# A change to a kernel

A Trainium2 kernel in raw Bass. Each change is traced through the code before it is run; then its result is given, and at the end why.

## The inputs

From the reference program:

~~~python
D_MODEL = 1024
BATCH = 1
SEQ = 1024
DEPTH = 1
DEC_BATCH = 8
DEC_SEQ = 4
PAST_LEN = 512
PAGE_SIZE = 128
HEAD_DIM = 64
A_HEADS = 8
A_WIDTH = A_HEADS * HEAD_DIM
CHUNK = 128
B_HEADS = 8
B_KV_HEADS = 4
B_WIDTH = B_HEADS * HEAD_DIM
KV_WIDTH = B_KV_HEADS * HEAD_DIM
MIX_WIDTH = A_WIDTH + B_WIDTH
IDX_HEADS = 4
IDX_DIM = 64
TOPK_MAX = 256
Q_BLOCK = 128
ROPE_THETA = 500000.0
ROT_DIM = HEAD_DIM // 4
ATTN_SCALE = HEAD_DIM ** -0.5
N_GROUPS = 4
EXPERTS_PER_GROUP = 8
N_EXPERTS = N_GROUPS * EXPERTS_PER_GROUP
TOP_K_EXPERTS = 2
D_EXPERT = 512
DEEPNORM_ALPHA = (2.0 * DEPTH) ** 0.25
DEEPNORM_BETA = (8.0 * DEPTH) ** -0.25
LN_EPS = 1e-5
S_AU = A_WIDTH
S_AV = S_AU + A_WIDTH
S_Q = S_AV + B_WIDTH
S_K = S_Q + KV_WIDTH
S_V = S_K + KV_WIDTH
S_QI = S_V + IDX_HEADS * IDX_DIM
S_KI = S_QI + IDX_DIM
IN_WIDTH = S_KI + IDX_HEADS
IN_SPLITS = (S_AU, S_AV, S_Q, S_K, S_V, S_QI, S_KI)
kernel_name = 'hymba_gmlp_dsa_hmoe_step'
~~~

The reference program's inputs, by name, type and shape:

~~~text
x_prompt: float32 [1, 1024, 1024]
x_sample: float32 [8, 4, 1024]
cache_k: float32 [1, 40, 128, 4, 64]
cache_v: float32 [1, 40, 128, 4, 64]
cache_kidx: float32 [1, 40, 128, 64]
page_table: int32 [8, 4]
c_prompt: float32 [1, 1024]
c_sample: float32 [8, 1024]
w_ada: float32 [1, 1024, 6144]
b_ada: float32 [1, 6144]
w_in: float32 [1, 1024, 2372]
a_ln_g: float32 [1, 8, 64]
a_ln_b: float32 [1, 8, 64]
w_spatial: float32 [1, 8, 128, 128]
b_spatial: float32 [1, 8, 128]
w_out: float32 [1, 1024, 1024]
ln1_g: float32 [1, 1024]
ln1_b: float32 [1, 1024]
w_group_router: float32 [1, 1024, 4]
w_expert_router: float32 [1, 1024, 4, 8]
w_gate: float32 [1, 32, 1024, 512]
w_up: float32 [1, 32, 1024, 512]
w_down: float32 [1, 32, 512, 1024]
ln2_g: float32 [1, 1024]
ln2_b: float32 [1, 1024]
~~~

## The kernel

This version passes the check below. Parts that the changes do not touch are left out, as marked.

~~~python
from contextlib import ExitStack
import numpy as np
import concourse.bass as bass
from concourse import mybir
F32 = mybir.dt.float32
I32 = mybir.dt.int32
U32 = mybir.dt.uint32
ALU = mybir.AluOpType
ACT = mybir.ActivationFunctionType
AX = mybir.AxisListType.X
P = 128
D = 1024
DC = D // P
SEQ = 1024
SEQS, DSEQ = 8, 4
NS = SEQS * DSEQ
TILES = SEQ // P
TOK = SEQ + NS
HD = 64
AH = 8
QH, KVH, IH = 8, 4, 4
PAST, PAGE = 512, 128
NPG = PAST // PAGE
TOPK_P, TOPK_S = 256, (PAST + DSEQ) // 4
# ... lines 25 to 31 left out
NEG_MASK = -1.0e30
NEG_INADM = -3.0e38
NEG_TAKEN = -3.4e38
MAXEXTRA = (2 * TOK) // P
SLOTS = NE + MAXEXTRA
GROUPS = [("idx", 2048, 324), ("q", 1024, 512), ("kv", 1536, 512), ("au", 0, 512), ("av", 512, 512)]
# ... lines 38 to 42 left out
def constants():
# ... lines 44 to 50 left out
    own = (p[:, None] % NS // DSEQ == np.arange(SEQS)[None]).astype(np.float32)
# ... lines 52 to 84 left out
def step_kernel(nc, a, outs):
# ... lines 86 to 102 left out
    with ExitStack() as keep, ExitStack() as tail:
        def sb(ctx, name, shape, dt=F32):
            return ctx.enter_context(nc.sbuf_tensor(name, shape, dt))
        def sem(ctx, name):
            return ctx.enter_context(nc.semaphore(name))
        psum = keep.enter_context(nc.psum_tensor("psum", [P, 8 * 512], F32))
        bank = [psum[:, 512 * i:512 * (i + 1)] for i in range(8)]
# ... lines 110 to 113 left out
        def c(name, r=P):
            n, w = at[name]
            return consts[0][0:r, n:n + w] if n < early else consts[1][0:r, n - early:n - early + w]
        logit = sb(keep, "logit", [P, TILES + 1, NG + NE])
        q_nat = sb(tail, "q_nat", [P, TILES + 1, QH * HD])
        kT = sb(tail, "kT", [P, 2, TOK])
        kiT = sb(tail, "kiT", [HD, TOK])
        v_nat = sb(tail, "v_nat", [P, TILES + 1, KVH * HD])
        mixa = sb(tail, "mixa", [P, 4, TOK])
        bias_at = [P * (t * (t + 1) // 2 - 3) for t in range(TILES)]
        bias = sb(tail, "bias", [P, bias_at[TILES - 1] + P * TILES])
# ... lines 125 to 152 left out
        def search_count(dve, v, then, m):
            na, nb = (2 * m + 1) * P, (2 * m + 2) * P
            bound = float(nb - 2 * TOPK_P + 1)
            then(v.tensor_scalar(above[:, 0:na], score_of(2 * m), cand[:, 0:1], bound - (na - TOPK_P), ALU.is_lt, ALU.add,
                                 accum_out=under[:, 0:1]))
# ... lines 158 to 166 left out
        def search_count_act(act, s, m, i):
# ... lines 168 to 170 left out
            s.activation(near[:, 0:keys], bias[:, bias_at[b]:bias_at[b] + keys], ACT.Sign, bias=cand[:, 1:2], scale=-1.0,
                         accum_out=under[:, 1:2]).then_inc(s_under, 1)
# ... lines 173 to 197 left out
        with ExitStack() as ctx:
# ... lines 199 to 300 left out
            with nc.Block() as block:
                @block.sync
                def _(sp):
# ... lines 304 to 322 left out
                    for s in range(SEQS):
                        sp.dma_start(wsb4[s * DSEQ:(s + 1) * DSEQ, :, :],
                                     a["w_spatial"][0, :, 0:DSEQ, 0:DSEQ].rearrange("h t s -> t h s")).then_inc(s_sp, 16)
# ... lines 326 to 344 left out
                    for t in range(TILES + 1):
# ... lines 346 to 349 left out
                        if t == TILES - 1:
                            sp.wait_ge(s_h, TILES)
                            for i in range(SEQS):
                                sp.dma_start(shift1[i * DSEQ:(i + 1) * DSEQ, :],
                                             mod_dram[1 + i, 0:D].partition_broadcast(DSEQ)).then_inc(s_bc, 16)
                                sp.dma_start(scale1[i * DSEQ:(i + 1) * DSEQ, :],
                                             mod_dram[1 + i, D:2 * D].partition_broadcast(DSEQ)).then_inc(s_bc, 16)
# ... lines 357 to 359 left out
                        sp.dma_start(new_v[t], v_nat[0:r, t, :]).then_inc(s_stv, 16)
                    sp.wait_ge(s_ln, TILES + 1)
                    sp.dma_start(chunk_v, vg[0:NS, TILES % 2, :]).then_inc(s_stv, 16)
# ... lines 363 to 366 left out
                def _(pool):
                    g = nc.gpsimd
                    count = [0]
                    def then(ins):
                        count[0] += 1
                        ins.then_inc(poolc, 1)
                        pool.wait_ge(poolc, count[0])
                    pool.wait_ge(s_const, 16)
                    pool.wait_ge(s_sp, 16 * (2 + 2 * SEQS))
                    g.tensor_tensor(wsp, wsp, c("tril").unsqueeze(1).to_broadcast([P, AH, P]), ALU.mult).then_inc(s_tril, 1)
# ... lines 377 to 413 left out
                    for t in range(TILES + 1):
# ... lines 415 to 421 left out
                        rotate(k_nat[0:r, t % 2, :].rearrange("p (n d) -> p n d", d=HD), t, r, KVH).then_inc(s_rot, 1)
# ... lines 423 to 446 left out
                def _(pe):
                    def fill(key, parts):
                        n = TRN[key]
                        if n >= 2:
                            pe.wait_ge(s_tre, n - 1)
                        for i, (col, src) in enumerate(parts):
                            r, w = src.shape[0], src.shape[-1]
                            last = nc.tensor.transpose(bank[n % 2][0:w, col:col + r], src, c("ident", r)[:, 0:r])
                        last.then_inc(s_trf, 1)
# ... lines 456 to 478 left out
                    for kind, t, i in STEPS:
# ... lines 480 to 482 left out
                        elif kind == "group":
                            n = 5 * t + i
                            _, n0, w = GROUPS[i]
# ... lines 486 to 521 left out
                        elif kind == "aT":
                            pe.wait_ge(s_am, t + 1)
                            fill(("aT", t, 0), [(P * j, u[0:r, t % 2, j * P:(j + 1) * P]) for j in range(4)])
                @block.scalar
                def _(act):
                    s = nc.scalar
                    def empty(key, parts):
                        n = TRN[key]
                        act.wait_ge(s_trf, n + 1)
                        for dst, src in parts:
                            last = s.activation(dst, src(bank[n % 2]), ACT.Copy)
                        last.then_inc(s_tre, 1)
# ... lines 534 to 536 left out
                    s.activation(cT[:, :, :], bank[0][:, 0:16 * DC].rearrange("p (c n) -> p c n", n=16)[:, :, 0:1 + SEQS], ACT.Copy).then_inc(s_tre, 1)
                    for j in range(2):
                        empty(("sp", 0, j), [(wspT[:, 4 * j:4 * j + 4, :], lambda b: b[:, :].rearrange("p (h t) -> p h t", h=4))])
                    empty(("spbd", 0, 0), [(wsbdT[:, :, :], lambda b: b[0:NS, 0:AH * NS].rearrange("p (h t) -> p h t", h=AH))])
                    def h_steps(t):
# ... lines 542 to 544 left out
                        for j in range(2):
                            empty(("h", t, j), [(hT[:, t % 2, 4 * j:4 * j + 4, 0:r],
# ... lines 547 to 549 left out
                    for kind, t, i in STEPS:
# ... lines 551 to 553 left out
                        elif kind == "group":
# ... lines 555 to 557 left out
                            src = bank[2 + n % 3][0:r, 0:w]
                            if name == "idx":
# ... lines 560 to 562 left out
                                last = s.activation(idx_nat[0:r, t % 2, :], src, ACT.Copy)
                            elif name == "q":
                                last = s.activation(q_nat[0:r, t, :], src, ACT.Copy)
                            elif name == "kv":
                                s.activation(k_nat[0:r, t % 2, :], src[:, 0:256], ACT.Copy)
                                last = s.activation(v_nat[0:r, t, :], src[:, 256:512], ACT.Copy)
                            elif name == "au":
                                if t >= 2:
                                    act.wait_ge(s_trf, TRN[("aT", t - 2, 0)] + 1)
                                last = s.activation(u[0:r, t % 2, :], src, ACT.Gelu_apprx_tanh)
                            else:
                                if t >= 2:
                                    act.wait_ge(s_spm, t - 1)
                                last = s.activation(vg[0:r, t % 2, :], src, ACT.Gelu_apprx_tanh)
                            last.then_inc(s_ev, 1)
                        elif kind == "post":
                            tok = slice(t * P, t * P + r)
                            empty(("post", t, 0), [(kT[:, :, tok], lambda b: b[:, 0:2 * P].rearrange("p (j r) -> p j r", j=2)[:, :, 0:r]),
# ... lines 581 to 583 left out
                            dst = qiT[:, :, :] if t < TILES else qi_s[:, :, :]
                            empty(("post", t, 1), [(dst, lambda b: b[0:HD, :].rearrange("p (h r) -> p h r", h=IH)[:, :, 0:r])])
                        elif kind == "score":
# ... lines 587 to 593 left out
                        elif kind == "try":
                            search_count_act(act, s, t, i)
                        elif kind == "mix":
# ... lines 597 to 599 left out
                            s.activation(spat[0:r, :], bank[7][0:r, :], ACT.Copy).then_inc(s_spe, 1)
                        elif kind == "aT":
                            empty(("aT", t, 0), [(mixa[:, :, t * P:t * P + r],
                                                  lambda b: b[:, :].rearrange("p (j r) -> p j r", j=4)[:, :, 0:r])])
                @block.vector
                def _(dve):
                    v = nc.vector
                    count = [0]
                    def then(ins):
                        count[0] += 1
                        ins.then_inc(dvec, 1)
                        dve.wait_ge(dvec, count[0])
# ... lines 612 to 619 left out
                    for kind, t, i in STEPS:
# ... lines 621 to 631 left out
                        elif kind == "begin":
                            search_begin(dve, v, then, t)
                        elif kind == "try":
                            search_count(dve, v, then, t)
                            search_step(dve, v, then, t, i)
                        elif kind == "pick":
                            search_end(dve, v, then, t)
                            for k in range(2):
                                for part in range(PICK):
# ... lines 641 to 649 stand in the diff
            qz = sb(ctx, "qz", [P, 2, QH, P])
            qzT = sb(ctx, "qzT", [P, 2, QH, P])
            prob = sb(ctx, "prob", [P, 3, SEQ])
            pT = sb(ctx, "pT", [P, 2, TILES, P])
            o_nat = sb(ctx, "o_nat", [P, 2, QH * HD])
            mx = sb(ctx, "mx", [P, TILES * QH])
            nmx = sb(ctx, "nmx", [P, TILES * QH])
            den = sb(ctx, "den", [P, TILES * QH])
            rden = sb(ctx, "rden", [P, TILES * QH])
            zero = sb(ctx, "zero", [P, D])
            causal = sb(ctx, "causal", [P, 3 * P])
            ring = v_pg[:, :, :].rearrange("p (b t) n -> p b (t n)", b=2).rearrange("p b (c n) -> p b c n", c=DC)
            modrow = sb(ctx, "modrow", [1 + SEQS, 2, 512])
            b_ada_w = [sem(pages, f"b_ada_w{i}") for i in range(2)]
# ... lines 664 to 681 left out
            ITEMS = [(t, h) for t in range(TILES) for h in range(QH)]
# ... lines 683 to 699 left out
            for kind, m in ORDER:
                if kind == "q":
                    BTR += [("q", m, 0), ("q", m, 1)]
                elif kind == "oT":
                    BTR.append(("oT", m, 0))
                elif kind == "pT":
                    BTR += [("pT", m, i) for i in range(1 + ITEMS[m][0] // 4)]
            BTRN = {k: n for n, k in enumerate(BTR)}
            with nc.Block() as block:
                @block.sync
                def _(sp):
                    sp.dma_start(pt[:, :], a["page_table"].rearrange("b n -> (b n)").unsqueeze(0)).then_inc(c_pt, 16)
# ... lines 712 to 727 left out
                    with sp.Fori(0, SEQS * NPG) as i:
                        page = sp.value_load(pt[0:1, bass.ds(i, 1)], min_val=0, max_val=a["cache_k"].shape[1] - 1)
                        sp.dma_start(ki_pg[:, bass.ds(i, 1), :], a["cache_kidx"][0, bass.ds(page, 1), :, :].rearrange("n p d -> p n d")).then_inc(c_pg[0], 16)
                        sp.dma_start(k_pg[:, bass.ds(i, 1), :], a["cache_k"][0, bass.ds(page, 1), :, :, :].rearrange("n p h d -> p n (h d)")).then_inc(c_pg[1], 16)
                    for i in range(2):
                        sp.wait_ge(b_modst[i], 16 * 4)
                        sp.wait_ge(c_pg[i], 16 * SEQS * NPG)
# ... lines 735 to 740 left out
                def _(pool):
# ... lines 742 to 744 left out
                    for t in range(TILES):
                        if t >= 2:
                            pool.wait_ge(b_trf, BTRN[("q", t - 2, 1)] + 1)
                        dst = qz[:, t % 2, :, :].rearrange("p (j b i) w -> p j b i w", j=2, b=2)
                        src = q_nat[:, t, :].rearrange("p (j b i w) -> p j b i w", j=2, b=2, i=2)
                        for b in range(2):
                            g.tensor_copy(dst[:, :, b, :, b * HD:(b + 1) * HD], src[:, :, b, :, :]).then_inc(b_qz, 1)
# ... lines 752 to 754 left out
                def _(pe):
                    def fill(key, parts):
                        n = BTRN[key]
                        if n >= 2:
                            pe.wait_ge(b_tre[n % 2], n // 2)
                        for i, src in enumerate(parts):
                            last = nc.tensor.transpose(bank[n % 2][:, i * P:(i + 1) * P], src, c("ident"))
                        last.then_inc(b_trf, 1)
                    for kind, m in ORDER:
                        t, h = ITEMS[m] if kind in ("S", "pT", "pv") else (m, 0)
                        if kind == "q":
                            pe.wait_ge(b_qz, 2 * (t + 1))
                            for i in range(2):
                                fill(("q", t, i), [qz[:, t % 2, 4 * i + k, :] for k in range(4)])
                        elif kind == "S":
# ... lines 770 to 783 left out
                        elif kind == "pT":
                            pe.wait_ge(b_exp, m + 1)
                            for i in range(1 + t // 4):
                                fill(("pT", m, i), [prob[:, m % 3, k * P:(k + 1) * P] for k in range(4 * i, min(4 * i + 4, t + 1))])
                        elif kind == "pv":
# ... lines 789 to 795 left out
                            for k in range(t + 1):
                                last = nc.tensor.matmul(bank[6 + t % 2][:, h * HD:(h + 1) * HD], pT[:, m % 2, k, :],
                                                        v_nat[:, k, kv * HD:(kv + 1) * HD], start=(k == 0), stop=(k == t))
                            last.then_inc(b_pv, 1)
                        elif kind == "ada":
# ... lines 801 to 810 left out
                        else:
                            pe.wait_ge(b_o, t + 1)
                            fill(("oT", t, 0), [o_nat[:, t % 2, k * P:(k + 1) * P] for k in range(4)])
                @block.scalar
                def _(act):
                    s = nc.scalar
                    def empty(key, dst, w):
                        n = BTRN[key]
                        act.wait_ge(b_trf, n + 1)
                        s.activation(dst, bank[n % 2][:, 0:w], ACT.Copy).then_inc(b_tre[n % 2], 1)
                    for kind, m in ORDER:
                        if kind == "q":
                            if m >= 2:
                                act.wait_ge(b_s, QH * (m - 1))
                            for i in range(2):
                                empty(("q", m, i), qzT[:, m % 2, 4 * i:4 * i + 4, :], 512)
                        elif kind == "oT":
                            empty(("oT", m, 0), q_nat[:, m, :], 512)
                        elif kind == "pT":
# ... lines 830 to 832 left out
                            s.activation(prob[:, m % 3, 0:keys], prob[:, m % 3, 0:keys], ACT.Exp, bias=nmx[:, m:m + 1],
                                         scale=HD ** -0.5, accum_out=den[:, m:m + 1]).then_inc(b_exp, 1)
# ... lines 835 to 839 left out
                            empty(("pT", m, 0), pT[:, m % 2, 0:w // P, :], w)
                @block.vector
                def _(dve):
                    v = nc.vector
                    v.memset(causal[:, P:2 * P], 0.0).then_inc(b_causal, 1)
                    for k in (0, 2):
                        v.tensor_scalar(causal[:, k * P:(k + 1) * P], c("later"), NEG_MASK, None, ALU.mult).then_inc(b_causal, 1)
                    dve.wait_ge(b_causal, 3)
                    count = [0]
                    def then(ins):
                        count[0] += 1
                        ins.then_inc(b_dve, 1)
                        dve.wait_ge(b_dve, count[0])
                    search_begin(dve, v, then, 3)
                    for m in range(len(ITEMS) + 2):
                        if m < len(ITEMS):
# ... lines 856 to 861 left out
                            src = psum[:, 512 * (2 + 2 * (m % 2)):512 * (2 + 2 * (m % 2)) + keys]
                            v.tensor_tensor_reduce(out=prob[:, m % 3, 0:keys], in0=src, in1=(bias[:, bias_at[t]:bias_at[t] + keys] if t >= 2 else causal[:, t * P:t * P + keys]),
                                                   scale=1.0, scalar=NEG_TAKEN, op0=ALU.add, op1=ALU.max,
                                                   accum_out=mx[:, m:m + 1]).then_inc(b_add, 1)
# ... lines 866 to 873 left out
                        if m >= 2:
# ... lines 875 to 882 left out
                            if h == QH - 1:
                                e = slice(t * QH, (t + 1) * QH)
                                dve.wait_ge(b_exp, m - 1)
                                v.reciprocal(rden[:, e], den[:, e]).then_inc(b_rd, 1)
# ... lines 887 to 890 left out
                                v.tensor_tensor(o_nat[:, t % 2, :].rearrange("p (h d) -> p h d", h=QH),
                                                bank[6 + t % 2].rearrange("p (h d) -> p h d", h=QH),
                                                rden[:, e].unsqueeze(2).to_broadcast([P, QH, HD]), ALU.mult).then_inc(b_o, 1)
# ... lines 894 to 897 left out
                        elif m == LAST_TRY + 1:
                            search_step(dve, v, then, 3, SEARCH - 1)
                            search_end(dve, v, then, 3)
                        elif LAST_TRY + 2 <= m < LAST_TRY + 2 + 2 * PICK:
# ... lines 902 to 907 stand in the diff
            qsel = sb(ctx, "qsel", [P, 2, SEQS, P])
            isel = sb(ctx, "isel", [HD, SEQS, P])
            kipT = sb(ctx, "kipT", [HD, 2, PAST])
# ... lines 911 to 923 stand in the diff
            c_tre = sem(ctx, "c_tre")
            c_qk = sem(ctx, "c_qk")
# ... lines 926 to 938 stand in the diff
                def _(sp):
                    for i in range(2):
                        sp.wait_ge(b_ada_w[i], 32 * 4)
                    with sp.Fori(0, SEQS * NPG) as i:
                        page = sp.value_load(pt[0:1, bass.ds(i, 1)], min_val=0, max_val=a["cache_v"].shape[1] - 1)
                        sp.dma_start(v_pg[:, bass.ds(i, 1), :], a["cache_v"][0, bass.ds(page, 1), :, :, :].rearrange("n p h d -> p n (h d)")).then_inc(c_pg[2], 16)
                @block.gpsimd
                def _(pool):
# ... lines 947 to 949 left out
                    dst = qzs[:, :, :].rearrange("p (j b i) w -> p j b i w", j=2, b=2)
                    src = q_nat[0:NS, TILES, :].rearrange("p (j b i w) -> p j b i w", j=2, b=2, i=2)
                    for b in range(2):
                        g.tensor_copy(dst[:, :, b, :, b * HD:(b + 1) * HD], src[:, :, b, :, :]).then_inc(c_qz, 1)
                @block.tensor
                def _(pe):
                    def fill(key, parts, w=P):
                        n = CTRN[key]
                        if n >= 2:
                            pe.wait_ge(c_tre, n - 1)
                        for i, src in enumerate(parts):
                            r, m = src.shape
                            last = nc.tensor.transpose(bank[n % 2][0:m, i * r:(i + 1) * r], src, c("ident", r)[:, 0:r])
                        last.then_inc(c_trf, 1)
                    pe.wait_ge(c_qz, 3)
                    fill(("q", 0, 0), [qzs[:, h, :] for h in range(QH)])
                    for i in range(2):
                        pe.wait_ge(c_pg[i], 16 * SEQS * NPG)
                    for s in range(SEQS + 1):
                        if s < SEQS:
                            fill(("ki", s, 0), [ki_pg[:, NPG * s + k, :] for k in range(NPG)])
                            for j in range(2):
                                fill(("k", s, j), [k_pg[:, NPG * s + k, j * P:(j + 1) * P] for k in range(NPG)])
                        if s >= 1:
                            r = s - 1
                            pe.wait_ge(c_tre, CTRN[("k", r, 1)] + 1)
                            if r == 0:
                                pe.wait_ge(c_sel, IH + QH)
                            new = slice(SEQ + r * DSEQ, SEQ + (r + 1) * DSEQ)
                            f = dict(start=(r == 0), stop=(r == SEQS - 1))
                            nc.tensor.matmul(bank[2][:, :], isel[:, r, :], kipT[:, r % 2, :], **f)
                            nc.tensor.matmul(bank[3][:, 0:DSEQ], isel[:, r, :], kiT[:, new], **f)
                            for j in range(2):
                                nc.tensor.matmul(bank[4 + j][:, :], qsel[:, j, r, :], kpT[:, r % 2, j, :], **f)
                                last = nc.tensor.matmul(bank[6 + j][:, 0:DSEQ], qsel[:, j, r, :], kT[:, j, new], **f)
                            last.then_inc(c_qk, 1)
# ... lines 986 to 1007 stand in the diff
                    def empty(key, dst, src):
                        n = CTRN[key]
                        act.wait_ge(c_trf, n + 1)
                        s_.activation(dst, src(bank[n % 2]), ACT.Copy).then_inc(c_tre, 1)
                    empty(("q", 0, 0), qzsT[:, :, :], lambda b: b[:, 0:QH * NS].rearrange("p (h n) -> p h n", h=QH))
                    for s in range(SEQS):
                        if s >= 2:
                            act.wait_ge(c_qk, s - 1)
# ... lines 1016 to 1035 stand in the diff
                    count = [0]
                    def then(ins):
                        count[0] += 1
                        ins.then_inc(c_dve, 1)
                        dve.wait_ge(c_dve, count[0])
                    def cols(name, r):
                        return c(name, r).rearrange("p (s n) -> p s n", s=SEQS)
                    for h in range(IH):
                        v.tensor_tensor(isel[:, :, h * NS:(h + 1) * NS], qi_s[:, h:h + 1, :].to_broadcast([HD, SEQS, NS]),
                                        cols("seqcol", HD), ALU.mult).then_inc(c_sel, 1)
                        v.tensor_copy(wrow[h * NS:(h + 1) * NS, :], w_i[0:NS, TILES, h:h + 1]).then_inc(c_dve, 1)
                        count[0] += 1
                    dve.wait_ge(c_tre, 1)
                    for h in range(QH):
                        v.tensor_tensor(qsel[:, h // 4, :, (h % 4) * NS:(h % 4 + 1) * NS], qzsT[:, h:h + 1, :].to_broadcast([P, SEQS, NS]),
                                        cols("seqcol", P), ALU.mult).then_inc(c_sel, 1)
                    dve.wait_ge(c_dve, count[0])
                    dve.wait_ge(c_qk, SEQS)
                    v.tensor_scalar(relw[:, 0:PAST], bank[2], 0.0, wrow[:, 0:1], ALU.max, ALU.mult).then_inc(c_w, 1)
                    v.tensor_scalar(relw[:, PAST:L], bank[3][:, 0:DSEQ], 0.0, wrow[:, 0:1], ALU.max, ALU.mult).then_inc(c_w, 1)
# ... lines 1056 to 1082 stand in the diff
            z = sb(ctx, "z", [P, 2, D])
            h2 = sb(ctx, "h2", [P, 2, D])
            h2T = sb(ctx, "h2T", [P, DC, P])
            vec = {n: sb(ctx, n, [P, D]) for n in ("gate1", "shift2", "scale2", "ln1_g", "ln1_b")}
# ... lines 1087 to 1107 left out
            with nc.Block() as block:
                @block.sync
                def _(sp):
# ... lines 1111 to 1121 left out
                    for t in range(TA):
# ... lines 1123 to 1129 left out
                        if t == TILES - 1:
                            for n, j in mods:
                                for i in range(SEQS):
                                    sp.dma_start(vec[n][i * DSEQ:(i + 1) * DSEQ, :],
                                                 mod_dram[1 + i, j * D:(j + 1) * D].partition_broadcast(DSEQ)).then_inc(d_v, 16)
# ... lines 1135 to 1137 left out
                def _(pe):
                    pe.wait_ge(d_w, 32)
                    for t in range(TA + 1):
                        if t < TA:
                            r = rows(t)
                            if t >= 2:
                                pe.wait_ge(d_z, t - 1)
                            for half in range(2):
                                for k in range(DC):
                                    lhs = mixa[:, k, t * P:t * P + r] if k < 4 else q_nat[:, t, (k - 4) * P:(k - 4) * P + r]
# ... lines 1148 to 1153 stand in the diff
                            for j in range(2):
                                if m >= 1:
                                    pe.wait_ge(d_tre, 2 * m - 1 + j)
                                for k in range(4):
                                    last = nc.tensor.transpose(bank[j][:, k * P:k * P + r], h2[0:r, m % 2, (4 * j + k) * P:(4 * j + k + 1) * P],
                                                               c("ident", r)[:, 0:r])
                                last.then_inc(d_trf, 1)
                            pe.wait_ge(d_tre, 2 * m + 2)
                            pe.wait_ge(d_v, 16 * 7)
                            if m >= 1:
                                pe.wait_ge(d_lge, m)
# ... lines 1165 to 1170 stand in the diff
                        r = rows(t)
                        for j in range(2):
                            act.wait_ge(d_trf, 2 * t + j + 1)
                            if t >= 1:
                                act.wait_ge(d_lg, t)
                            nc.scalar.activation(h2T[:, 4 * j:4 * j + 4, 0:r], bank[j].rearrange("p (k r) -> p k r", k=4)[:, :, 0:r],
# ... lines 1177 to 1182 stand in the diff
                    for t in range(TA):
                        r, b = rows(t), t % 2
                        pool.wait_ge(d_mv, t + 1)
                        g.tensor_scalar(mv[0:r, b, 1:2], mv[0:r, b, 1:2], EPS, None, ALU.add).then_inc(d_pool, 1)
# ... lines 1187 to 1198 left out
                def _(dve):
                    v = nc.vector
                    count = [0]
                    def then(ins):
# ... lines 1203 to 1208 stand in the diff
                        r, b = rows(t), t % 2
                        zz = z[0:r, b, :]
                        dve.wait_ge(d_mm, t + 1)
                        dve.wait_ge(d_v, 16 * 7 if t < TILES else 16 * (7 + 3 * SEQS))
# ... lines 1213 to 1215 left out
                        v.tensor_tensor(zz, psum[0:r, 512 * (2 + 2 * b):512 * (4 + 2 * b)], vec["gate1"][0:r, :], ALU.mult).then_inc(d_z, 1)
                        dve.wait_ge(d_z, t + 1)
                        dve.wait_ge(d_x[b], 16 * (t // 2 + 1))
                        then(v.scalar_tensor_tensor(out=zz, in0=xr[0:r, b, :], scalar=ALPHA, in1=zz, op0=ALU.mult, op1=ALU.add))
# ... lines 1220 to 1225 stand in the diff
                        v.tensor_tensor(zz, zz, vec["ln1_b"][0:r, :], ALU.add).then_inc(d_x1, 1)
        tail.close()
        consts.append(sb(keep, "const_r", [P, table.shape[1] - early]))
# ... lines 1229 to 1236 left out
        weights = keep.enter_context(ExitStack())
# ... lines 1238 to 1245 left out
        with ExitStack() as ctx:
# ... lines 1247 to 1283 left out
            with nc.Block() as block:
                @block.sync
                def _(sp):
# ... lines 1287 to 1291 left out
                def _(dve):
# ... lines 1293 to 1295 left out
                    def then(ins):
                        count[0] += 1
                        ins.then_inc(e_dve, 1)
                        dve.wait_ge(e_dve, count[0])
                    def bc(x, *shape):
                        return x.to_broadcast(list(shape))
                    def one_hot(dst, x, top, n, priority, scratch):
                        then(v.tensor_tensor(scratch, x, bc(top.unsqueeze(2), P, TA, n), ALU.is_equal))
                        then(v.tensor_tensor(scratch, scratch, bc(priority.unsqueeze(1), P, TA, n), ALU.mult))
                        then(v.tensor_reduce(pm[:, :], scratch, AX, ALU.max))
                        then(v.tensor_tensor(dst, scratch, bc(pm[:, :].unsqueeze(2), P, TA, n), ALU.is_equal))
                    G = logit[:, :, 0:NG]
                    E = logit[:, :, NG:NG + NE].rearrange("p t (g e) -> p t g e", g=NG)
                    first = c("first")
                    then(v.tensor_reduce(gmax[:, :], G, AX, ALU.max))
                    then(v.tensor_tensor(gs[:, :, :], G, bc(gmax[:, :].unsqueeze(2), P, TA, NG), ALU.subtract))
                    DV["gs"] = count[0]
                    one_hot(ohg[:, :, :], G, gmax[:, :], NG, first[:, 0:NG], gpri[:, :, :])
                    then(v.tensor_tensor(prod[:, :, :, :], E, bc(ohg[:, :, :].unsqueeze(3), P, TA, NG, EPG), ALU.mult))
                    then(v.tensor_reduce(el[:, :, :], prod[:, :, :, :].rearrange("p t g e -> p t e g"), AX, ALU.add))
                    for k in range(2):
                        then(v.tensor_reduce(m12[:, k, :], el[:, :, :], AX, ALU.max))
                        one_hot(oh[k][:, :, :], el[:, :, :], m12[:, k, :], EPG, first, pri[:, :, :])
# ... lines 1319 to 1323 left out
                    for k in range(2):
                        then(v.tensor_tensor(mk[k][:, :, :].rearrange("p t (g e) -> p t g e", g=NG),
                                             bc(oh[k][:, :, :].unsqueeze(2), P, TA, NG, EPG), bc(ohg[:, :, :].unsqueeze(3), P, TA, NG, EPG), ALU.mult))
                        then(v.tensor_tensor(mk[k][:, :, :], mk[k][:, :, :], bc(c("valid").unsqueeze(2), P, TA, NE), ALU.mult))
                    v.tensor_tensor(msum[:, :, :], mk[0][:, :, :], mk[1][:, :, :], ALU.add).then_inc(e_m, 1)
                    dve.wait_ge(e_exp, 2)
                    then(v.tensor_reduce(gsum[:, :], gs[:, :, :], AX, ALU.add))
                    then(v.reciprocal(gw[:, :], gsum[:, :]))
                    then(v.tensor_scalar(pm[:, :], ex[:, :], 1.0, None, ALU.add))
                    then(v.reciprocal(pm[:, :], pm[:, :]))
# ... lines 1334 to 1340 left out
                    then(v.tensor_tensor(over[:, :, :], bc(base[:, TA, :].unsqueeze(2), P, NE, 8), bc(c("steps").unsqueeze(1), P, NE, 8), ALU.is_gt))
                    then(v.tensor_reduce(extra[:, :], over[:, :, :], AX, ALU.add))
# ... lines 1343 to 1345 left out
                    for k in range(2):
                        for dst, src in ((rr, rank[:, :, :]), (eb, bc(ebase[:, :].unsqueeze(1), P, TA, NE)),
# ... lines 1348 to 1375 left out
                def _(act):
                    act.wait_ge(e_dve, DV["gs"])
                    nc.scalar.activation(gs[:, :, :], gs[:, :, :], ACT.Exp).then_inc(e_exp, 1)
                    act.wait_ge(e_dve, DV["ex"])
                    nc.scalar.activation(ex[:, :], ex[:, :], ACT.Exp).then_inc(e_exp, 1)
                @block.tensor
                def _(pe):
                    pe.wait_ge(e_m, 1)
                    m = msum[:, :, :].rearrange("p t e -> p (t e)")
                    nc.tensor.matmul(bank[2][:, 0:TA * NE], c("before"), m, start=True, stop=True).then_inc(e_pre, 1)
# ... lines 1386 to 1390 left out
        with ExitStack() as ctx:
# ... lines 1392 to 1450 left out
                    last = nc.tensor.transpose(bank[1 if k < 4 else 7][:, (k % 4) * P:(k % 4 + 1) * P], x[:, k, :], c("ident"))
# ... lines 1452 to 1455 left out
                    last = nc.tensor.transpose(bank[0][:, k * P:(k + 1) * P], h[:, k, :], c("ident"))
                return last
            with nc.Block() as block:
                @block.sync
                def _(sp):
# ... lines 1461 to 1465 left out
                    with sp.Fori(0, (NE - 2) // 2) as i:
                        for b in range(2):
                            e = 2 * i + b
                            for n, w, used in (("g", wg, f_g), ("u", wu, f_u), ("d", wd, f_d)):
                                src = {"g": wg_v, "u": wu_v, "d": wd_v}[n][bass.ds(e + 2, 1), :, :, :].rearrange("e p k n -> p (e k) n")
                                sp.wait_ge(used, e + 1)
                                sp.dma_start(w[:, b, :, :], src).then_inc(f_w[n][b], 16)
# ... lines 1473 to 1482 left out
                def _(pool):
# ... lines 1484 to 1495 left out
                def _(pe):
# ... lines 1497 to 1545 left out
                def _(act):
                    s = nc.scalar
                    def x_part(e, b):
                        act.wait_ge(f_tx, e + 1)
                        s.activation(xgT[:, b, 0:4, :], bank[1], ACT.Copy).then_inc(f_xa, 1)
                    def hid_part(e, b):
                        act.wait_ge(f_th, e)
                        s.activation(hidT[:, b, :, :], bank[0], ACT.Copy).then_inc(f_ht, 1)
                    def y_part(e, b, half):
# ... lines 1555 to 1557 left out
                        s.activation(yy[:, b, 0:512], bank[4], ACT.Copy).then_inc(f_ya, 1)
                        act.wait_ge(f_ya, e)
                        act.wait_ge(f_yv, e)
                        dst = ys_v[e - 1] if type(e) is int else ys_v[bass.ds(e - 1, 1), :, :].rearrange("e p n -> p (e n)")
                        act.dma_start(dst, yy[:, b, :]).then_inc(f_st[b], 16)
# ... lines 1563 to 1578 left out
                    def extra(e, b, half):
# ... lines 1580 to 1585 left out
                        s.activation(yy[:, b, 0:512], bank[4], ACT.Copy).then_inc(f_ya, 1)
                        act.wait_ge(f_ya, e + 1)
                        act.wait_ge(f_yv, e + 1)
                        dst = ys_v[e] if type(e) is int else ys_v[bass.ds(e, 1), :, :].rearrange("e p n -> p (e n)")
                        act.dma_start(dst, yy[:, b, :]).then_inc(x_st, 16)
                    extras(act, n_extra, extra)
                @block.vector
                def _(dve):
# ... lines 1594 to 1627 left out
        with ExitStack() as ctx:
# ... lines 1629 to 1648 left out
            with nc.Block() as block:
                @block.sync
                def _(sp):
                    for i in range(SEQS):
                        sp.dma_start(gate2_s[i * DSEQ:(i + 1) * DSEQ, :],
                                     mod_dram[1 + i, 5 * D:6 * D].partition_broadcast(DSEQ)).then_inc(g_gv, 16)
# ... lines 1655 to 1666 left out
                def _(pool):
# ... lines 1668 to 1697 left out
                def _(act):
                    for t in range(TA + 2):
                        if t < TA:
                            r, b = rows(t), t % 4
                            act.wait_ge(g_y[b], 32 * (t // 4 + 1))
                            nc.scalar.activation(y1[0:r, b, :], y1[0:r, b, :], ACT.Copy, scale=weight[0:r, 0, t:t + 1]).then_inc(g_w1, 1)
                        if t >= 2:
# ... lines 1705 to 1707 left out
                            nc.scalar.activation(x, x, ACT.Copy, scale=mv[0:r, t % 2, 1:2]).then_inc(g_norm, 1)
                @block.vector
                def _(dve):
                    v = nc.vector
                    count = [0]
                    def then(ins):
                        count[0] += 1
                        ins.then_inc(g_dve, 1)
                        dve.wait_ge(g_dve, count[0])
# ... lines 1717 to 1756 left out
~~~

## The check

Each version is built for the chip and then run in the instruction-level simulator with its race detector on. The run must end, and the outputs must be finite and agree with the reference within bounds. A version can fail by a data race, a semaphore race, a deadlock, NaN or inf, wrong values, a read of memory that it has not written, or a refusal by the build. The simulator fills memory that was never written with NaN and refuses most reads of bytes that still belong to an earlier tile.

## Change 1, to the kernel above

~~~diff
--- before.py
+++ after.py
@@ -641,9 +641,12 @@
                                     pick(dve, v, then, t, k, part)
         pages = tail.enter_context(ExitStack())
         pt = sb(pages, "pt", [1, SEQS * NPG], I32)
-        ki_pg = sb(pages, "ki_pg", [P, SEQS * NPG, HD])
-        k_pg = sb(pages, "k_pg", [P, SEQS * NPG, KVH * HD])
         v_pg = sb(pages, "v_pg", [P, SEQS * NPG, KVH * HD])
+        top = sb(pages, "top", [P, 8])
+        st = sb(pages, "st", [P, 2, 4])
+        key_pages = pages.enter_context(ExitStack())
+        ki_pg = sb(key_pages, "ki_pg", [P, SEQS * NPG, HD])
+        k_pg = sb(key_pages, "k_pg", [P, SEQS * NPG, KVH * HD])
         c_pt = sem(pages, "c_pt")
         c_pg = [sem(pages, f"c_pg{i}") for i in range(3)]
         with ExitStack() as ctx:
@@ -902,6 +905,12 @@
                             k, part = divmod(m - LAST_TRY - 2, PICK)
                             pick(dve, v, then, 3, k, part)
         L = PAST + DSEQ
+        sc = bias[:, 0:L]
+        pr = bias[:, L:3 * L].rearrange("p (j n) -> p j n", j=2)
+        pn = bias[:, 3 * L:3 * L + 2 * NS].rearrange("p (j n) -> p j n", j=2)
+        pnT = bias[0:NS, 4 * L:4 * L + 2 * P].rearrange("p (j n) -> p j n", j=2)
+        prT = bias[:, 5 * L:5 * L + 2 * PAST].rearrange("p (j k n) -> p j k n", j=2, k=NPG)
+        c_nmx, c_exp, c_pn, c_trp, c_trpe, c_o, c_out = (sem(pages, n) for n in ("c_nmx", "c_exp", "c_pn", "c_trp", "c_trpe", "c_o", "c_out"))
         with ExitStack() as ctx:
             qzs = sb(ctx, "qzs", [NS, QH, P])
             qzsT = sb(ctx, "qzsT", [P, QH, NS])
@@ -911,13 +920,6 @@
             kpT = sb(ctx, "kpT", [P, 2, 2, PAST])
             wrow = sb(ctx, "wrow", [P, 1])
             relw = sb(ctx, "relw", [P, L])
-            sc = sb(ctx, "sc", [P, L])
-            top = sb(ctx, "top", [P, 8])
-            pr = sb(ctx, "pr", [P, 2, L])
-            pn = sb(ctx, "pn", [P, 2, NS])
-            prT = sb(ctx, "prT", [P, 2, NPG, P])
-            pnT = sb(ctx, "pnT", [NS, 2, P])
-            st = sb(ctx, "st", [P, 2, 4])
             c_qz = sem(ctx, "c_qz")
             c_sel = sem(ctx, "c_sel")
             c_trf = sem(ctx, "c_trf")
@@ -926,13 +928,7 @@
             c_w = sem(ctx, "c_w")
             c_sum = sem(ctx, "c_sum")
             c_dve = sem(ctx, "c_dve")
-            c_nmx = sem(ctx, "c_nmx")
-            c_exp = sem(ctx, "c_exp")
-            c_pn = sem(ctx, "c_pn")
-            c_o = sem(ctx, "c_o")
-            c_out = sem(ctx, "c_out")
             CTR = [("q", 0, 0)] + [(k, s, j) for s in range(SEQS) for k, j in (("ki", 0), ("k", 0), ("k", 1))]
-            CTR += [x for j in range(2) for x in (("p", j, 0), ("pn", j, 0))]
             CTRN = {k: n for n, k in enumerate(CTR)}
             with nc.Block() as block:
                 @block.sync
@@ -986,22 +982,6 @@
                     pe.wait_ge(c_w, 2)
                     nc.tensor.matmul(bank[2][:, :], c("sametok"), relw[:, 0:PAST], start=True, stop=True)
                     nc.tensor.matmul(bank[3][:, 0:DSEQ], c("sametok"), relw[:, PAST:L], start=True, stop=True).then_inc(c_sum, 1)
-                    for j in range(2):
-                        pe.wait_ge(c_pn, j + 1)
-                        fill(("p", j, 0), [pr[:, j, k * P:(k + 1) * P] for k in range(NPG)])
-                        fill(("pn", j, 0), [pn[:, j, :]])
-                    pe.wait_ge(c_pg[2], 16 * SEQS * NPG)
-                    for j in range(2):
-                        out = bank[2 + j][:, 0:P]
-                        pe.wait_ge(c_tre, CTRN[("pn", j, 0)] + 1)
-                        nc.tensor.matmul(out, v_nat[0:NS, TILES, j * P:(j + 1) * P], pnT[:, j, :], start=True, stop=False, skip_group_check=True)
-                        o3 = out.rearrange("p (h n) -> p h n", h=4)
-                        for s in range(SEQS):
-                            for k in range(NPG):
-                                m = prT[:, j, k, :].rearrange("p (h n) -> p h n", h=4)[:, :, s * DSEQ:(s + 1) * DSEQ]
-                                last = nc.tensor.matmul(o3[:, :, s * DSEQ:(s + 1) * DSEQ], v_pg[:, NPG * s + k, j * P:(j + 1) * P], m,
-                                                        start=False, stop=(s == SEQS - 1 and k == NPG - 1), skip_group_check=True)
-                        last.then_inc(c_o, 1)
                 @block.scalar
                 def _(act):
                     s_ = nc.scalar
@@ -1016,20 +996,6 @@
                         empty(("ki", s, 0), kipT[:, s % 2, :], lambda b: b[0:HD, :])
                         for j in range(2):
                             empty(("k", s, j), kpT[:, s % 2, j, :], lambda b: b)
-                    for j in range(2):
-                        act.wait_ge(c_nmx, j + 1)
-                        s_.activation(pr[:, j, :], pr[:, j, :], ACT.Exp, bias=st[:, j, 1:2], scale=HD ** -0.5,
-                                      accum_out=st[:, j, 2:3]).then_inc(c_exp, 1)
-                    for j in range(2):
-                        empty(("p", j, 0), prT[:, j, :, :], lambda b: b.rearrange("p (k n) -> p k n", k=NPG))
-                        empty(("pn", j, 0), pnT[:, j, :], lambda b: b[0:NS, 0:P])
-                    for j in range(2):
-                        act.wait_ge(c_o, j + 1)
-                        for hh in range(4):
-                            src, dst = HD * (hh // 2), HD * (hh % 2)
-                            chunk = 2 * j + hh // 2
-                            s_.activation(q_nat[dst:dst + HD, TILES, chunk * P:chunk * P + NS],
-                                          bank[2 + j][src:src + HD, hh * NS:(hh + 1) * NS], ACT.Copy).then_inc(c_out, 1)
                 @block.vector
                 def _(dve):
                     v = nc.vector
@@ -1056,27 +1022,11 @@
                     dve.wait_ge(c_sum, 1)
                     v.tensor_copy(sc[:, 0:PAST], bank[2])
                     then(v.tensor_tensor(sc[:, PAST:L], bank[3][:, 0:DSEQ], c("newneg"), ALU.add))
-                    for _ in range(TOPK_S // 8):
-                        then(v.max(out=top[:, :], in_=sc[:, :]))
-                        then(v.match_replace(out=sc[:, :], in_to_replace=top[:, :], in_values=sc[:, :], imm_value=NEG_TAKEN))
-                    then(v.max(out=top[:, :], in_=sc[:, :]))
-                    then(v.memset(top[:, TOPK_S % 8:8], NEG_TAKEN))
-                    then(v.match_replace(out=sc[:, :], in_to_replace=top[:, :], in_values=sc[:, :], imm_value=NEG_TAKEN))
-                    then(v.tensor_scalar(sc[:, :], sc[:, :], NEG_TAKEN, NEG_MASK, ALU.not_equal, ALU.mult))
                     for j in range(2):
-                        v.tensor_tensor(pr[:, j, 0:PAST], bank[4 + j], sc[:, 0:PAST], ALU.add)
-                        then(v.tensor_tensor(pr[:, j, PAST:L], bank[6 + j][:, 0:DSEQ], sc[:, PAST:L], ALU.add))
-                        then(v.tensor_reduce(st[:, j, 0:1], pr[:, j, :], AX, ALU.max))
-                        v.tensor_scalar(st[:, j, 1:2], st[:, j, 0:1], -HD ** -0.5, None, ALU.mult).then_inc(c_nmx, 1)
-                    for j in range(2):
-                        dve.wait_ge(c_exp, j + 1)
-                        then(v.reciprocal(st[:, j, 3:4], st[:, j, 2:3]))
-                        then(v.tensor_scalar(pr[:, j, :], pr[:, j, :], st[:, j, 3:4], None, ALU.mult))
-                        v.tensor_tensor(pn[:, j, :].rearrange("p (s n) -> p s n", s=SEQS),
-                                        pr[:, j:j + 1, PAST:L].to_broadcast([P, SEQS, DSEQ]),
-                                        c("own").unsqueeze(2).to_broadcast([P, SEQS, DSEQ]), ALU.mult).then_inc(c_pn, 1)
+                        v.tensor_copy(pr[:, j, 0:PAST], bank[4 + j])
+                        v.tensor_copy(pr[:, j, PAST:L], bank[6 + j][:, 0:DSEQ])
         TA = TILES + 1
-        pages.close()
+        key_pages.close()
         with ExitStack() as ctx:
             w_o = sb(ctx, "w_o", [P, DC, D])
             xr = sb(ctx, "xr", [P, 2, D])
@@ -1148,6 +1098,16 @@
                                     last = nc.tensor.matmul(bank[2 + 2 * (t % 2) + half][0:r, :], lhs, w_o[:, k, half * 512:(half + 1) * 512],
                                                             start=(k == 0), stop=(k == DC - 1))
                             last.then_inc(d_mm, 1)
+                        if t == TILES - 1:
+                            for j in range(2):
+                                pe.wait_ge(c_pn, j + 1)
+                                if j >= 1:
+                                    pe.wait_ge(c_trpe, 2 * j)
+                                for k in range(NPG):
+                                    last = nc.tensor.transpose(bank[7][:, k * P:(k + 1) * P], pr[:, j, k * P:(k + 1) * P], c("ident"))
+                                last.then_inc(c_trp, 1)
+                                pe.wait_ge(c_trpe, 2 * j + 1)
+                                nc.tensor.transpose(bank[7][0:NS, 0:P], pn[:, j, :], c("ident")).then_inc(c_trp, 1)
                         if t >= 1:
                             m, r = t - 1, rows(t - 1)
                             pe.wait_ge(d_h2, m + 1)
@@ -1165,6 +1125,20 @@
                             for k in range(DC):
                                 last = nc.tensor.matmul(bank[6][0:r, 0:NG + NE], h2T[:, k, 0:r], rw[:, k, :], start=(k == 0), stop=(k == DC - 1))
                             last.then_inc(d_lg, 1)
+                        if t == TILES - 1:
+                            pe.wait_ge(c_trpe, 4)
+                            pe.wait_ge(c_pg[2], 16 * SEQS * NPG)
+                            for j in range(2):
+                                out = bank[7][:, j * P:(j + 1) * P]
+                                nc.tensor.matmul(out, v_nat[0:NS, TILES, j * P:(j + 1) * P], pnT[:, j, :], start=True, stop=False, skip_group_check=True)
+                                o3 = out.rearrange("p (h n) -> p h n", h=4)
+                                for s in range(SEQS):
+                                    for k in range(NPG):
+                                        m = prT[:, j, k, :].rearrange("p (h n) -> p h n", h=4)[:, :, s * DSEQ:(s + 1) * DSEQ]
+                                        last = nc.tensor.matmul(o3[:, :, s * DSEQ:(s + 1) * DSEQ], v_pg[:, NPG * s + k, j * P:(j + 1) * P], m,
+                                                                start=False, stop=(s == SEQS - 1 and k == NPG - 1), skip_group_check=True)
+                                last.then_inc(c_o, 1)
+                            pe.wait_ge(c_out, QH)
                 @block.scalar
                 def _(act):
                     for t in range(TA):
@@ -1177,6 +1151,25 @@
                                                  ACT.Copy).then_inc(d_tre, 1)
                         act.wait_ge(d_lg, t + 1)
                         nc.scalar.activation(logit[0:r, t, :], bank[6][0:r, 0:NG + NE], ACT.Copy).then_inc(d_lge, 1)
+                        if t == TILES - 4:
+                            for j in range(2):
+                                act.wait_ge(c_nmx, j + 1)
+                                nc.scalar.activation(pr[:, j, :], pr[:, j, :], ACT.Exp, bias=st[:, j, 1:2], scale=HD ** -0.5,
+                                                     accum_out=st[:, j, 2:3]).then_inc(c_exp, 1)
+                        if t == TILES - 3:
+                            for j in range(2):
+                                act.wait_ge(c_trp, 2 * j + 1)
+                                nc.scalar.activation(prT[:, j, :, :], bank[7].rearrange("p (k n) -> p k n", k=NPG), ACT.Copy).then_inc(c_trpe, 1)
+                                act.wait_ge(c_trp, 2 * j + 2)
+                                nc.scalar.activation(pnT[:, j, :], bank[7][0:NS, 0:P], ACT.Copy).then_inc(c_trpe, 1)
+                        if t == TILES - 2:
+                            act.wait_ge(c_o, 2)
+                            for j in range(2):
+                                for hh in range(4):
+                                    src, dst = HD * (hh // 2), HD * (hh % 2)
+                                    chunk = 2 * j + hh // 2
+                                    nc.scalar.activation(q_nat[dst:dst + HD, TILES, chunk * P:chunk * P + NS],
+                                                         bank[7][src:src + HD, j * P + hh * NS:j * P + (hh + 1) * NS], ACT.Copy).then_inc(c_out, 1)
                 @block.gpsimd
                 def _(pool):
                     g = nc.gpsimd
@@ -1203,6 +1196,27 @@
                         count[0] += 1
                         ins.then_inc(d_dve, 1)
                         dve.wait_ge(d_dve, count[0])
+                    ROUNDS = TOPK_S // 8 + 1
+                    def select(first, end):
+                        for n in range(first, end):
+                            then(v.max(out=top[:, :], in_=sc))
+                            if n == ROUNDS - 1:
+                                then(v.memset(top[:, TOPK_S % 8:8], NEG_TAKEN))
+                            then(v.match_replace(out=sc, in_to_replace=top[:, :], in_values=sc, imm_value=NEG_TAKEN))
+                    def mask_scores():
+                        then(v.tensor_scalar(sc, sc, NEG_TAKEN, NEG_MASK, ALU.not_equal, ALU.mult))
+                        for j in range(2):
+                            then(v.tensor_tensor(pr[:, j, :], pr[:, j, :], sc, ALU.add))
+                            then(v.tensor_reduce(st[:, j, 0:1], pr[:, j, :], AX, ALU.max))
+                            v.tensor_scalar(st[:, j, 1:2], st[:, j, 0:1], -HD ** -0.5, None, ALU.mult).then_inc(c_nmx, 1)
+                    def normalise():
+                        for j in range(2):
+                            dve.wait_ge(c_exp, j + 1)
+                            then(v.reciprocal(st[:, j, 3:4], st[:, j, 2:3]))
+                            then(v.tensor_scalar(pr[:, j, :], pr[:, j, :], st[:, j, 3:4], None, ALU.mult))
+                            v.tensor_tensor(pn[:, j, :].rearrange("p (s n) -> p s n", s=SEQS),
+                                            pr[:, j:j + 1, PAST:L].to_broadcast([P, SEQS, DSEQ]),
+                                            c("own").unsqueeze(2).to_broadcast([P, SEQS, DSEQ]), ALU.mult).then_inc(c_pn, 1)
                     v.memset(logit[:, TILES, :], 0.0).then_inc(d_dve, 1)
                     count[0] += 1
                     for t in range(TA):
@@ -1220,6 +1234,12 @@
                         v.bn_stats(stat[0:r, b, 0, :], z[0:r, b, 0:512])
                         then(v.bn_stats(stat[0:r, b, 1, :], z[0:r, b, 512:1024]))
                         v.bn_aggr(mv[0:r, b, :], stat[0:r, b, :, :]).then_inc(d_mv, 1)
+                        if t < TILES - 3:
+                            select(t * ROUNDS // (TILES - 3), (t + 1) * ROUNDS // (TILES - 3))
+                        elif t == TILES - 3:
+                            mask_scores()
+                        elif t == TILES - 2:
+                            normalise()
                         dve.wait_ge(d_rs, t + 1)
                         then(v.tensor_scalar(zz, zz, mv[0:r, b, 0:1], mv[0:r, b, 1:2], ALU.subtract, ALU.mult))
                         then(v.tensor_tensor(zz, zz, vec["ln1_g"][0:r, :], ALU.mult))
~~~

### Trace

1. The hunks, in order.
- `top`, `st` move to `pages`; `ki_pg`, `k_pg` move to a new stack `key_pages`.
- `sc`, `pr`, `pn`, `pnT`, `prT` become views of `bias`; semaphores `c_nmx`, `c_exp`, `c_pn`, `c_o`, `c_out` move to `pages`; `c_trp`, `c_trpe` are new.
- The old tiles, semaphores and the `p`/`pn` entries of `CTR` are removed.
- The decode block loses PE's transposes and PV matmuls (with the wait on `c_pg[2]`), ACT's Exp and copies, and DVE's top-k. DVE now copies banks 4 to 7 into `pr`.
- `pages.close()` becomes `key_pages.close()`.
- The output block, PE at t = 7: transposes into `bank[7]`, PV matmuls into `bank[7]`, wait on `c_out`.
- ACT: Exp at t = 4, copies at t = 5, `q_nat` writes at t = 6.
- DVE: `select` at t = 0..4, `mask_scores` at t = 5, `normalise` at t = 6.

2. Views. L = 516. `bias` has 128·25 + 1024 = 4224 columns. `sc` covers 0:516, `pr` 516:1548, `pn` 1548:1612, `pnT` 2064:2320, `prT` 2580:3604. The ranges are disjoint and in bounds. The printed readers of `bias` belong to earlier blocks. The printed code reuses banks and buffers across blocks with no wait; the closing lines of those blocks are left out.

3. Stacks. `key_pages` is entered into `pages`, and its tiles are the last SBUF allocations before the inner contexts, which have closed by `key_pages.close()`. The order is last in, first out. `pt`, `v_pg`, `top` and `st` are now released by `tail.close()`. `v_pg` holds 32·256·4 = 32 KiB per partition and stays live through the output block. `ki_pg` and `k_pg` free 40 KiB. The output block's printed tiles: `w_o` 32 KiB, `xr`, `z`, `h2` 8 KiB each, `h2T` 4 KiB, `vec` 20 KiB, 80 KiB in all. The attention block held `qz` 8, `qzT` 8, `prob` 12, `pT` 8, `o_nat` 4, `zero` 4, `modrow` 4, `causal` 1.5, about 50 KiB, plus the 40 KiB of key pages: 90 KiB on the same base. So 80 is below 90 for the printed tiles; lines 1087 to 1107 are left out and the total cannot be formed.

4. `select` ranges. TOPK_S = 129, ROUNDS = 17. With divisor 5 the ranges are 0:3, 3:6, 6:10, 10:13, 13:17. Round 16 gets the memset of `top[:, 1:8]`. That gives 16·8 + 1 = 129 picks, matching the removed loop. Each `max` and `match_replace` goes through `then`, which waits for completion.

5. First reads of `sc` and `pr`. Both are written by DVE at the end of the decode block. The `pr` copies follow `dve.wait_ge(c_qk, SEQS)`, so banks 4 to 7 are complete. They carry no increment. The next writes to banks 4 and 5 and the first read of `pr` lie in the next block, so the order rests on the block boundary. The old add `bank + sc` equals the new copy followed by the add in `mask_scores`.

6. Does the interleaved wait chain close into a cycle? Dependencies per loop index:
- PE loop t: output matmul t (needs `d_z` ≥ t−1), then router part for m = t−1 (needs `d_h2` ≥ t, `d_tre` ≥ 2m+2).
- ACT loop t: needs `d_trf` ≥ 2t+1 and `d_lg` ≥ t+1, both from PE loop t+1.
- DVE loop t: needs `d_mm` ≥ t+1 from PE loop t.

7. Middle trips. ACT loop 4 ends at `act.wait_ge(c_nmx, j + 1)`. `c_nmx` comes from DVE loop 5, which needs `d_mm` ≥ 6 from PE loop 5; that matmul needs only `d_z` ≥ 4. PE loop 5 needs `d_tre` ≥ 10 from ACT loop 4, issued before the `c_nmx` wait. So `c_nmx` reaches 2 and `c_exp` reaches 2.

8. ACT loop 5 needs PE loop 6's transposes for m = 5, which need `d_h2` ≥ 6, downstream of DVE loop 5, which finishes without ACT loop 5. ACT then waits `c_trp` ≥ 1. PE loop 6 ends. PE loop 7 issues matmul 7 (`d_z` ≥ 6, from DVE loop 5), then waits `c_pn` ≥ 1. DVE loop 6 needs `d_mm` ≥ 7, from PE loop 6, and `c_exp` is already 2. `normalise` comes before `d_rs`, so `c_pn` reaches 2. The waits in lines 1213 to 1215 are left out.

9. Bank 7 handover. j = 0: four transposes, `c_trp` = 1; ACT copies `prT`, `c_trpe` = 1; PE waits for 1, transposes `pn`, `c_trp` = 2; ACT copies, `c_trpe` = 2. j = 1: PE waits `c_trpe` ≥ 2, then 3; the counts end at 4 and 4. PE and ACT never hold bank 7 together. Elsewhere this block uses banks 0 to 6 only. Each of these semaphores has one incrementing engine, and the Trainium skill, PSUM — Partial Sum Buffer, states that matmuls complete in program order, so `last` stands for all four transposes.

10. Last trips. PE loop 7, m = 6, waits `d_lge` ≥ 6, given in ACT loop 5. ACT loop 6 copies `h2T`, PE gives `d_lg` = 7, waits `c_trpe` ≥ 4 and `c_pg[2]` ≥ 512, runs PV, `c_o` = 2. ACT waits `c_o` ≥ 2 before any read of bank 7, writes eight pieces, `c_out` = 8. PE waits for 8 before loop 8 reads `q_nat[:, 8, ...]`. The chain has no cycle.

11. Two groups in one bank. Does j = 1's `start=True` spoil j = 0? The same page states that a first matmul clears the bank's bits, not its data. Group 0 is complete by then, and nothing adds to columns 0:128 afterwards. Each start matmul writes all 128 partitions × 128 columns, so later matmuls accumulate on set bits. The read offset `j * P + hh * NS` matches `out`.

12. Same-engine neighbours. `st[:, j, 1:2]` is read by ACT behind `c_nmx`. `pr` is read by the `pn` product behind `then`, and by PE behind `c_pn`. The `pn` product has two SBUF inputs, both starting at partition 0. `c("own")`, `c("ident")` and `v_nat` live in outer stacks. The removed wait on `c_pg[2]` reappears in step 10; the decode block now ends with `v_pg` loads possibly in flight, and `v_pg` and `c_pg` remain allocated.

13. Weighing. No printed line leads to a race, cycle or wrong value. The riskiest new access is ACT's read of `bank[7]` against PE's second group, closed by `act.wait_ge(c_o, 2)`. The open points are the SBUF total and the unwaited DMAs at the block end. The forecast is a pass.

Verdict before the run: it passes the check (chance of passing: 77 in 100).

### Result

The version passed the check.

## Why change 1 passed

A near version failed with a data race:

~~~text
PsumBankConflict: PSUM bank conflict (core 0): Activation READ(psum) and the earlier PE WRITE(psum) both use PSUM bank 7, partitions 0-31, and nothing orders them: the earlier instruction is PE instruction #1977 and engine Activation is only synchronized with PE instructions through #1968.
Prior Instruction I-6630 :  PE Matmult out=[dt.float32@psum_set+3716:[[4096, 128], [32, 4], [1, 4]]] in=[dt.float32@bias_set+3480:[[4224, 128], [32, 4], [1, 4]], dt.float32@v_pg_set+1920:[[8192, 128], [1, 128]]] start_tensor_calc=False stop_tensor_calc=False tile_size=(128, 128) tile_position=(0, 0) 
[cut]
~~~

From that version to this one:

~~~diff
--- before.py
+++ after.py
@@ -1164,6 +1164,6 @@
                                 nc.scalar.activation(pnT[:, j, :], bank[7][0:NS, 0:P], ACT.Copy).then_inc(c_trpe, 1)
                         if t == TILES - 2:
+                            act.wait_ge(c_o, 2)
                             for j in range(2):
-                                act.wait_ge(c_o, j + 1)
                                 for hh in range(4):
                                     src, dst = HD * (hh // 2), HD * (hh % 2)
~~~

The tightest place is `bank[7]`, which now takes both PV groups, each in its own 128 columns: `out = bank[7][:, j * P:(j + 1) * P]`. Before the change each `j` had its own bank, `bank[2 + j]`, so the per-`j` wait `act.wait_ge(c_o, j + 1)` was enough there.

The near version kept that per-`j` wait inside the loop. With `c_o` at 1, ACT copies columns 0:128 while PE still accumulates group 1 into columns 128:256. The message names that pair: an Activation read and PE Matmult I-6630 on bank 7, partitions 0-31. The output offset 3716 is 7·512 + 132, so it lies in the `j = 1` columns at `s = 1`; its inputs are `bias` at 3480 (inside `prT`, 2580:3604) and `v_pg`. Activation was synchronized only through #1968, before #1977.

The rule comes from the message and from the Trainium skill, PSUM — Partial Sum Buffer: two engines on one bank and quadrant collide even on disjoint columns, so the guard goes by bank, not by address. Hoisting `act.wait_ge(c_o, 2)` above the `j` loop holds every ACT read until both groups have completed, since each group's `last` matmul increments `c_o`. The chip was not run.

The trace in hindsight. Step 10 decided it, with "ACT waits `c_o` ≥ 2 before any read of bank 7", and step 13 named that access and `act.wait_ge(c_o, 2)` as the riskiest place; the near version failed exactly there. One remark in step 2 is false: the closing lines of the earlier blocks are not left out. The last lines of the first, attention and decode blocks stand in the diff and are followed by no wait; only the ends of the SP and Pool sections of the first two are left out. Steps 2 and 5 rested on the block boundary itself, step 3 on the left-out tile list of the output block, and step 8 on left-out DVE waits. The pass settles, for the build and the simulator, the SBUF total, the order across block boundaries and the `v_pg` loads that no printed line of the decode block waits for.

To carry over. When a change packs matmul groups that had separate PSUM banks into columns of one bank and quadrant, check that the evacuating engine waits for the last PE write to the bank, not only for the group whose columns it reads, or that PE holds the next group until the earlier one is evacuated.
